# A change to a kernel

A Trainium2 kernel in Tile. Each change is traced through the code before it is run; then its result is given, and at the end why.

## The inputs

From the reference program:

~~~python
D_MODEL = 1024
BATCH = 1
SEQ = 256
DEPTH = 2
N_MIXERS = 4
GROUP_WIDTH = D_MODEL // N_MIXERS
HEAD_DIM = 64
N_HEADS = GROUP_WIDTH // HEAD_DIM
D_FF = ((8 * D_MODEL // 3 + 127) // 128) * 128
CONV_WIDTH = 3
CHUNK = 128
ROPE_BASE = 10000.0
RET_DECAY_EXP0 = 5
RWKV_W_RANK = 32
RWKV_A_RANK = 32
RWKV_G_RANK = 64
RWKV_COLS = 3 * GROUP_WIDTH + 2 * RWKV_W_RANK + 2 * RWKV_A_RANK + RWKV_G_RANK
MLSTM_COLS = 4 * GROUP_WIDTH + 4 * N_HEADS
P_TOTAL = 3 * GROUP_WIDTH + 4 * GROUP_WIDTH + RWKV_COLS + MLSTM_COLS
RMS_EPS = 1e-6
RWKV_GN_EPS = 64e-5
kernel_name = 'hybrid_parallel_mixer_encoder'
_first_inputs = setup_inputs
_narrow_inputs = setup_inputs
~~~

The reference program's inputs, by name, type and shape:

~~~text
x: float32 [1, 256, 1024]
norm_g: float32 [2, 6, 1024]
ffn_w_gate: float32 [2, 2, 1024, 2816]
ffn_w_up: float32 [2, 2, 1024, 2816]
ffn_w_down: float32 [2, 2, 2816, 1024]
w_in: float32 [2, 1024, 3792]
w_out: float32 [2, 1024, 1024]
conv_w: float32 [2, 3, 256]
conv_b: float32 [2, 256]
ret_decay_logit: float32 [2, 2, 4]
rwkv_mu: float32 [2, 960]
rwkv_w0: float32 [2, 2, 256]
rwkv_w2: float32 [2, 2, 32, 256]
rwkv_a0: float32 [2, 2, 256]
rwkv_a2: float32 [2, 2, 32, 256]
rwkv_g2: float32 [2, 64, 256]
rwkv_k_k: float32 [2, 256]
rwkv_k_a: float32 [2, 256]
rwkv_r_k: float32 [2, 4, 64]
rwkv_ln_w: float32 [2, 256]
rwkv_ln_b: float32 [2, 256]
mlstm_i_bias: float32 [2, 2, 4]
mlstm_f_bias: float32 [2, 2, 4]
mlstm_norm_w: float32 [2, 256]
~~~

## The kernel

This version passes the check below. Parts that the changes do not touch are left out, as marked.

~~~python
from contextlib import ExitStack, contextmanager, nullcontext
import numpy as np
import concourse.bass as bass
import concourse.tile as tile
from concourse import mybir
from concourse._compat import with_exitstack
F32 = mybir.dt.float32
F32R = mybir.dt.float32r
BF16 = mybir.dt.bfloat16
AF = mybir.ActivationFunctionType
ALU = mybir.AluOpType
AX = mybir.AxisListType
PSUM = bass.MemoryType.PSUM
P = 128
S = 256
D = 1024
DEPTH = 2
DFF = 2816
NFB = DFF // P
H = 4
HD = 64
L = 64
RMS_EPS = 1e-6
GN_EPS = 64e-5
EMH = 0.6065306597126334
_CSPEC = [
# ... lines 27 to 29 left out
_COFF = {}
# ... lines 31 to 34 left out
NCST = _o
# ... lines 36 to 59 left out
def _rel():
    d = np.arange(384)[None] - np.arange(P)[:, None] - 128
    return np.concatenate([np.maximum(d, 0), np.maximum(-d, 0)], 1).astype(np.float32)
_PSPEC = [
# ... lines 64 to 66 left out
_POFF = {}
# ... lines 68 to 71 left out
NPAR = _o
_Z = {"cb": 0, "cc": 256, "ch": 512, "rq": 768, "rk": 1024, "rv": 1280, "rg": 1536, "zw": 1792,
      "mq": 2752, "mk": 3008, "mv": 3264, "mo": 3520, "mi": 3776, "mf": 3784}
def _rng(a, n):
    return list(range(a, a + n))
def _blocks():
    zw = _Z["zw"]
    wl, al, gl = zw + 768, zw + 832, zw + 896
    b = [_rng(zw + 128 * i, 128) for i in range(6)]
    b.append(_rng(wl, 64) + _rng(al, 32) + _rng(_Z["mi"], 8) + [-1] * 24)
    b.append(_rng(gl, 64) + _rng(al + 32, 32) + _rng(_Z["mf"], 8) + [-1] * 24)
    return b
@with_exitstack
def tile_encoder(ctx: ExitStack, tc: tile.TileContext, x_in, wffn, win, wout, gains, params, idn, cst, rel, out, dbg=None):
    nc = tc.nc
    dbg = dbg or {}
    kp = ctx.enter_context(tc.tile_pool(name="kp", bufs=1))
    rawp = ctx.enter_context(tc.tile_pool(name="rawp", bufs=4))
    wp = ctx.enter_context(tc.tile_pool(name="wp", bufs=8))
    bigp = ctx.enter_context(tc.tile_pool(name="bigp", bufs=1))
    sp = ctx.enter_context(tc.tile_pool(name="sp", bufs=2))
    ps = ctx.enter_context(tc.tile_pool(name="ps", bufs=1, space=PSUM))
    PD, PA, PY = 2, 2, 3
    V, A, G, T = nc.vector, nc.scalar, nc.gpsimd, nc.tensor
    def tt(out, a, b, op, eng=V):
        eng.tensor_tensor(out=out, in0=a, in1=b, op=op)
    def mul(out, a, b, eng=V):
        tt(out, a, b, ALU.mult, eng)
    def add(out, a, b, eng=V):
        tt(out, a, b, ALU.add, eng)
    def sub(out, a, b, eng=V):
        tt(out, a, b, ALU.subtract, eng)
    def ts(out, a, s1, op0, s2=None, op1=None):
        if op1 is None:
            V.tensor_scalar(out=out, in0=a, scalar1=s1, scalar2=None, op0=op0)
        else:
            V.tensor_scalar(out=out, in0=a, scalar1=s1, scalar2=s2, op0=op0, op1=op1)
    def stt(out, a, s, b, op0, op1):
        V.scalar_tensor_tensor(out=out, in0=a, scalar=s, in1=b, op0=op0, op1=op1)
    def act(out, a, f, **kw):
        return A.activation(out, a, f, **kw)
    def red(out, a, op=ALU.add):
        V.tensor_reduce(out=out, in_=a, axis=AX.X, op=op)
    def f(a):
        return a.bitcast(F32)
    def k4(shape, dt=F32, name="k4"):
        return bigp.tile(shape, dt, tag="k4", bufs=13, name=name)
    def m4(shape, dt=F32, name="m4"):
        return bigp.tile(shape, dt, tag="m4", bufs=13, name=name)
    def w4(shape, dt=F32R, name="w4"):
        return wp.tile(shape, dt, tag="w4", name=name)
    def s2(name, shape=(P, 2, S), dt=F32):
        return sp.tile(list(shape), dt, tag="s2", bufs=6, name=name)
    def s1(name, shape=(P, S), dt=F32):
        return sp.tile(list(shape), dt, tag="s1", bufs=4, name=name)
    def a1(name, shape=(P, S), dt=F32):
        return sp.tile(list(shape), dt, tag="a1", bufs=3, name=name)
    def dump(name, ap):
        if name in dbg:
            nc.sync.dma_start(out=dbg[name], in_=ap)
    x = [[kp.tile([P, 512], F32, name=f"x{tk}{h}") for h in range(2)] for tk in range(2)]
    def load_x(tk, h):
        nc.sync.dma_start(out=x[tk][h], in_=x_in[tk * P:(tk + 1) * P, h * 512:(h + 1) * 512])
    ident = kp.tile([P, P], F32, name="ident")
    lg = kp.tile([P, DEPTH, 16], F32, name="lg")
    nhalf = kp.tile([P, 8], F32, name="nhalf")
    G.memset(nhalf, -0.5)
    misc = kp.tile([P, 3], F32, name="misc")
    ones1, gneps, warm = misc[:, 0:1], misc[:, 1:2], misc[:, 2:3]
    G.memset(ones1, 1.0)
    G.memset(gneps, GN_EPS)
    C = kp.tile([P, NCST], F32, name="C")
    pair = kp.tile([P, 8], F32R, name="pair")
    par, dv = {}, {}
    def c_(n):
        o, w = _COFF[n]
        return C[:, o:o + w]
    SB = [[kp.tile([P, 2, 2, L], F32, name=f"SB{d}{i}") for i in range(2)] for d in range(2)]
# ... lines 150 to 152 left out
    def p_(l, n):
        o, w = _POFF[n]
        return par[l][:, o:o + w]
    def load_small(l):
# ... lines 157 to 167 left out
        t = par[l] = sp.tile([P, NPAR], F32, tag="par", bufs=1, name=f"par{l}")
        nc.sync.dma_start(out=t, in_=params[l])
        t = dv[l] = sp.tile([P, 30], F32, tag="dv", bufs=2, name=f"dv{l}")
# ... lines 171 to 177 left out
    def held(*ins):
        with ExitStack() as c:
            for i in ins:
                c.enter_context(tc.issue_after(i.ins))
            yield
    class Stream:
        def __init__(self, dram, name, hold=None, first=False):
            self.hold, self.first = hold or {}, first
            self.dram, self.name, self.i, self.n = dram, name, 0, dram.shape[1] // 1024
            self.raw = None
        def next(self, pool=None):
            r = rawp.tile([P, 1024], F32, tag="raw", name=f"{self.name}raw{self.i}")
            nc.sync.dma_start(out=r, in_=self.dram[:, self.i * 1024:(self.i + 1) * 1024])
            if self.first and self.i == 1:
                load_x(1, 0)
                load_x(1, 1)
            new = pool or (w4, w4)
            hi = new[0]([P, 1024], F32R, name=f"{self.name}hi{self.i}")
            lo = new[1]([P, 1024], F32R, name=f"{self.name}lo{self.i}")
            n = 2 if self.i < SPLITC else 1
            with held(*self.hold.get(self.i, ())):
                for c in range(n):
                    cs = slice(c * 1024 // n, (c + 1) * 1024 // n)
                    act(hi[:, cs], r[:, cs], AF.Copy)
                    sub(lo[:, cs], r[:, cs], f(hi[:, cs]))
            self.i += 1
            return hi, lo
    TERMS = ((0, 0), (0, 1), (1, 0))
    def gain(l, i):
        t = k4([P, D], name=f"gain{l}_{i}")
        nc.scalar.dma_start(out=t, in_=gains[l, i:i + 1, :].broadcast_to([P, D]))
        return t
    def rstd(ms, n, name):
        r = sp.tile([P, 8], F32, tag="rstd", bufs=4, name=name)
        tt(r[:, 0:n], ms, nhalf[:, 0:n], ALU.pow, G)
        return r
    def new_xt(l, i):
        new = m4 if i == 2 else k4
        return [new([P, 2, 2, S], F32R, name=f"XT{l}_{i}{q}") for q in range(4)]
    def xt(XT, k, a):
        return XT[k // 2][:, k % 2, a, :]
    def xt2(XT, k):
        return XT[k // 2][:, k % 2, :, :]
    def norm_t(XT, g, tk, tag, hold=()):
        st = sp.tile([P, 3], F32, tag="st", bufs=4, name="st")
        xg = k4([P, D], name="xg")
        for h in range(2):
            hs = slice(h * 512, (h + 1) * 512)
            jk = sp.tile([P, 512], BF16, tag="jk", bufs=1, name="jk")
# ... lines 227 to 234 left out
        def turn():
            for q in range(2):
                part(q)
            return (scaled, scaled2), ends
        ends = []
        def part(q):
            pt = ps.tile([P, 4, P], F32, tag=tag, bufs={"d": PD, "a": PA, "y": PY}[tag], name="pt")
            for k in range(4):
                T.transpose(pt[:, k, :], xg[:, (q * 4 + k) * P:(q * 4 + k + 1) * P], ident)
            for j in range(2):
                t = XT[2 * q + j]
                hi, src = t[:, :, 0, tk * P:(tk + 1) * P], pt[:, 2 * j:2 * j + 2, :]
                ends[:] = (act(hi, src, AF.Copy),
                           V.tensor_tensor(out=t[:, :, 1, tk * P:(tk + 1) * P], in0=src, in1=f(hi), op=ALU.subtract))
        return turn
    def resid(g, yt, tk, half):
        c = 2.0 if half else 1.0
        st = sp.tile([P, 3], F32, tag="st3", bufs=4, name="st3")
        for h in range(2):
            jk = sp.tile([P, 512], BF16, tag="jk", bufs=1, name="jk")
# ... lines 255 to 263 left out
    def ytiles(name):
        return [[ps.tile([P, 512], F32, tag="a" if a and b and PY < 4 else "y", bufs=PA if a and b and PY < 4 else PY, name=f"{name}_{a}{b}") for b in range(2)] for a in range(2)]
    def rowgemm(yt, hT, wd, tk, first, last):
        for i, (a, b) in enumerate(TERMS):
            for h in range(2):
                T.matmul(yt[h], lhsT=hT[:, a, tk * P:(tk + 1) * P], rhs=wd[b][:, h * 512:(h + 1) * 512],
                         start=first and i == 0, stop=last and i == 2)
    def colgemm_y(dst, w, XT, hold=None):
        n = 0
        for k in range(8):
            for a, b in TERMS:
                with tc.issue_after(hold.ins) if hold and n == 0 else nullcontext():
                    T.matmul(dst, lhsT=w[a][:, k * P:(k + 1) * P], rhs=xt(XT, k, b), start=n == 0, stop=n == 23)
                n += 1
            if k % KD == KD - 1:
                yield 0.32 * KD
    TA, TB, TC, SG = 4, 2, 5, 2
    NPRO, NEPI, SPLITC, WARM, W_FIN, ZW = 3, 7, 4, 8, 4.0, 2
    RATIO, RATIO2, W_PREP, W_INV, GRAIN, R1, R2, WQ, QG, KD = 0.8, 0.6, 4, 12, 0.8, 1.4, 2.2, 0.12, 8, 2
    def ffn(hold, l, j, XT, before2, ahead, after, first, last, mix_next):
        st = Stream(wffn[l, j], f"f{l}{j}_", hold, first)
        ws, hts = {}, {}
        def fetch_ab(fb):
            new = (m4, m4) if fb == 2 or (fb == 1 and hold is None) else None
            ws[fb] = [st.next(new), st.next(new)]
        def fetch_d(fb):
            n = fb - (NFB - NEPI)
            new = (k4, m4)
            if n >= 0 and not last:
                if mix_next:
                    new = (m4, m4) if n < 4 else (k4, m4) if n == 4 else (k4, k4)
                else:
                    new = (k4, m4) if n < 3 else (m4, m4)
            ws[fb].append(st.next(new))
        def new_ht(fb):
            if fb >= NFB - 3:
                hts[fb] = sp.tile([P, 2, S], F32R, tag="d2", bufs=3, name="hT")
            else:
                hts[fb] = s2("hT", dt=F32R)
        def half_block(fb, tk, inside=None):
            wa, wb = ws[fb][:2]
            pg = ps.tile([P, 2, P], F32, tag="d", bufs=PD, name="pgh")
# ... lines 306 to 318 left out
        def half_fin(fb, tk, h):
            ph = ps.tile([P, P], F32, tag="o", bufs=1, name="ph")
            T.transpose(ph, h, ident)
            hT = hts[fb]
            act(hT[:, 0, tk * P:(tk + 1) * P], ph, AF.Copy)
            sub(hT[:, 1, tk * P:(tk + 1) * P], ph, f(hT[:, 0, tk * P:(tk + 1) * P]))
        def block(fb):
            wa, wb = ws[fb][:2]
            gu = []
            for u in range(2):
                pg = ps.tile([P, 2, S], F32, tag="d", bufs=PD, name="pg")
# ... lines 330 to 345 left out
        def rows(fbs, tk):
            for h in range(2):
                for fb in fbs:
                    for i, (a, b) in enumerate(TERMS):
                        ins = T.matmul(y[tk][h], lhsT=hts[fb][:, a, tk * P:(tk + 1) * P], rhs=ws[fb][2][b][:, h * 512:(h + 1) * 512],
                                       start=fb == 0 and i == 0, stop=fb == NFB - 1 and i == 2)
            return ins
# ... lines 353 to 424 left out
    def split_out(dst, src_ps):
        act(dst[:, 0], src_ps, AF.Copy)
        sub(dst[:, 1], src_ps, f(dst[:, 0]))
    def mixers(hold, l, XT, before2, ahead, after):
        st = Stream(win[l], f"i{l}_", hold)
        D_ = dv[l]
        PR = lambda n: p_(l, n)
        def vg(before2):
            pv = [ps.tile([P, 512], F32, tag="d", bufs=PD, name=f"pvg{i}") for i in range(2)]
# ... lines 434 to 444 left out
        def vg_y():
            pv = [ps.tile([P, 512], F32, tag="d", bufs=PD, name=f"pvh{i}") for i in range(2)]
            pvh.extend(pv)
            for j in range(4):
                w = st.next()
                for tk in range(2):
                    for k in (2 * j, 2 * j + 1):
                        for i, (a, b) in enumerate(TERMS):
                            T.matmul(pv[tk], lhsT=xt(XT, k, a)[:, tk * P:(tk + 1) * P],
                                     rhs=w[b][:, (k % 2) * 512:(k % 2 + 1) * 512], start=k == 0 and i == 0, stop=k == 7 and i == 2)
                        yield 0.64
        pvh = []
        pv = vg(before2)
        v1 = sp.tile([P, 2, H, HD + 1], F32, tag="v1", bufs=1, name="v1")
        G.memset(v1[:, :, :, HD:HD + 1], 1.0)
        og = sp.tile([P, 2, 256], F32, tag="og", bufs=1, name="og")
# ... lines 461 to 465 left out
        def new_yt(m):
            yT[m] = (k4 if m == 2 else m4)([P, 2, 2, S], F32R, name=f"yT{l}_{m}")
        zs2 = [k4([P, 4, S], name=f"zs{i}") for i in range(2)]
        def zblock(b, w=None):
            for t in zblock_y(b, w):
                pass
        def zblock_y(b, w=None):
            zb = zs2[b // 4][:, b % 4, :]
            pz = ps.tile([P, 512], F32, tag="d", bufs=PD, name="pz")
            yield from colgemm_y(pz[:, 0:S], w or st.next(), XT)
            zp = sp.tile([P, S + 2], F32, tag="zp", bufs=2, name="zp")
            G.memset(zp[:, 0:1], 0.0)
            G.memset(zp[:, S + 1:S + 2], 0.0)
            act(zp[:, 1:S + 1], pz[:, 0:S], AF.Copy)
            sh = sp.tile([P, S], F32, tag="sh", bufs=2, name="sh")
            add(sh, zp[:, 0:S], zp[:, 2:S + 2], G)
            ts(zb, zp[:, 1:S + 1], D_[:, b:b + 1], ALU.mult)
            stt(zb, sh, D_[:, 8 + b:9 + b], zb, ALU.mult, ALU.add)
        for b in (6, 7, 2, 3):
            zblock(b)
        zr, zk, zv, zg = zs2[0][:, 0:2, :], zs2[0][:, 2:4, :], zs2[1][:, 0:2, :], zs2[1][:, 2:4, :]
        half = [slice(0, 64), slice(64, 128)]
        def headsum(dst, a):
            for tk in range(2):
                for p in range(2):
                    T.matmul(dst[:, tk, 2 * p:2 * p + 2], lhsT=a[:, p, tk * P:(tk + 1) * P], rhs=c_("bd")[:, 0:65:64],
                             start=tk == 0 and p == 0, stop=True, skip_group_check=True)
        def headspread(dst, r):
            for p in range(2):
                for tk in range(2):
                    for h in range(2):
                        T.matmul(dst[half[h], p, tk * P:(tk + 1) * P], lhsT=r[:, tk, 2 * p + h:2 * p + h + 1].broadcast_to([P, 64]),
                                 rhs=ident, start=p == 0 and tk == 0, stop=True, skip_group_check=True)
# ... lines 499 to 501 left out
        r8 = slice(96, 104)
        xf = s1("xf")
        gA, gB = m4([P, 2, 2, S], name="gA"), m4([P, 4, S], name="gB")
        Fw, gT, Mrow, mi, lf = gA[:, 0], gA[:, 1, 0], gB[:, 0:2], gB[:, 2], gB[:, 3]
        G.memset(gT, 0.0)
        MR = sp.tile([P, 2, S], F32R, tag="d2", bufs=3, name="MR")
# ... lines 508 to 516 left out
        def some(n):
            for i in range(n):
                next(z0, None)
        for d in range(2):
            pw = ps.tile([P, 2, S], F32, tag="y", bufs=PY, name="pw")
            pa = ps.tile([P, 2, S], F32, tag="y", bufs=PY, name="pa")
# ... lines 523 to 531 left out
            if d == 0:
                pn = ps.tile([P, 2, 4], F32, tag="y", bufs=PY, name="pn")
                headsum(pn, sq)
                rk = sp.tile([P, 2, 4], F32, tag="rk", bufs=1, name="rk")
# ... lines 536 to 561 left out
        prk = ps.tile([P, 2, S], F32, tag="y", bufs=PY, name="prk")
        headspread(prk, rk)
        kk = s2("kk")
        for p in range(2):
            stt(kk[:, p, :], zk[:, p, :], D_[:, 28 + p:29 + p], prk[:, p, :], ALU.mult, ALU.mult)
        kkn = s2("kkn")
        ts(kkn, kk, -2.0, ALU.mult)
        zw = [st.next() for b in range(2)]
        qw = [st.next((m4, m4)) for b in range(2)]
        ar = [k4([P, 8, 2, L], name=f"ar{d}") for d in range(2)]
        bk = [k4([P, 2, 4, 2, L], name=f"bk{d}") for d in range(2)]
        kd = k4([P, 4, S], name="kd")
        PL = sp.tile([P, 16], F32, tag="PL", bufs=1, name="PL")
        GA, GR = [None, None], [None, None]
        gmask = c_("gmask").rearrange("p (o c) -> p o c", o=1).broadcast_to([P, 4, L])
        for d in range(2):
            E4 = E1.rearrange("p (a n) t -> p a n t", a=4)[:, 2 * d:2 * d + 2]
            ar4 = ar[d].rearrange("p (a n) s t -> p a n s t", a=2)
            def tv(a):
                v = a if d == 0 else a[:, ::-1]
                return v.rearrange("p (n t) -> p n t", t=L)
            for p in range(2):
                dp = 2 * d + p
                ee = e2[:, dp, :].rearrange("p (n t) -> p n t", t=L)
                act(kd[:, dp, :], tha[:, dp, :], AF.Identity, scale=D_[:, 24 + p:25 + p], bias=D_[:, 26 + p:27 + p])
                mul(ar4[:, p, :, 1, :], E4[:, p], tv(zr[:, p, :]), G)
                stt(tha[:, dp, :], tha[:, dp, :], 1.0, kk[:, p, :], ALU.add, ALU.mult)
                mul(bk[d][:, p, :, p, :], ee, tv(tha[:, dp, :]))
                mul(ar4[:, p, :, 0, 1:L], E4[:, p, :, 0:L - 1], tv(kkn[:, p, :])[:, :, 1:L])
                G.tensor_copy(out=ar4[:, p, :, 0, 0:1], in_=tv(kkn[:, p, :])[:, :, 0:1])
                mul(kd[:, dp, :], kd[:, dp, :], zk[:, p, :])
                mul(bk[d][:, p, :, 1 - p, :], ee, tv(kd[:, dp, :]))
        V.tensor_copy(out=PL, in_=E1[:, :, L - 1])
        for b in (4, 5):
            zblock(b, zw[b - 4])
        def finish(o_, gate, m, scale=None):
            sq_ = m4([P, 2, S], name="sq_")
            act(sq_, o_, AF.Square, scale=0.125)
            ms = sp.tile([P, 8], F32, tag="ms8", bufs=2, name="ms8")
            red(ms, sq_.rearrange("p a (h v) -> p (a h) v", v=HD))
            ts(ms, ms, RMS_EPS, ALU.add)
            r = rstd(ms, 8, "r8")
            mul(gate, gate, o_)
            g4 = gate.rearrange("p a (h v) -> p (a h) v", v=HD)
            mul(g4, g4, r.rearrange("p (h o) -> p h o", o=1).broadcast_to([P, 8, HD]))
            yield W_FIN
            pt = ps.tile([P, 2, S], F32, tag="a", bufs=PA, name="ptf")
            for c in range(2):
                for tk in range(2):
                    T.transpose(pt[:, c, tk * P:(tk + 1) * P], gate[:, tk, c * P:(c + 1) * P], ident)
            new_yt(m)
            if scale is None:
                split_out(yT[m], pt)
            else:
                for c in range(2):
                    act(yT[m][:, 0, c, :], pt[:, c, :], AF.Copy, scale=scale[:, c:c + 1])
                    stt(yT[m][:, 1, c, :], pt[:, c, :], scale[:, c:c + 1], f(yT[m][:, 0, c, :]), ALU.mult, ALU.subtract)
        hold = {}
        def rwkv():
            yield W_PREP
            for d in range(2):
                GA[d], GR[d] = k4([P, 2, 8, L], name=f"GA{d}"), k4([P, 2, 8, L], name=f"GR{d}")
                for p in range(2):
                    for h in range(2):
                        hs = slice(64 * h, 64 * h + 64)
                        pg = ps.tile([P, 4, P], F32, tag="y", bufs=PY, name="pgr")
                        for n in range(4):
                            T.matmul(pg[:, n, :], lhsT=bk[d][hs, p, n, :, :].rearrange("p a t -> p (a t)"),
                                     rhs=ar[d][hs, 4 * p + n, :, :].rearrange("p a t -> p (a t)"),
                                     start=n == 0, stop=True, skip_group_check=True)
                            if n % 2:
                                yield 0.44
                        mul(GA[d][:, p, 4 * h:4 * h + 4, :], pg[:, :, 0:L], gmask)
                        act(GR[d][:, p, 4 * h:4 * h + 4, :], pg[:, :, L:2 * L], AF.Copy)
                    for u in range(2):
                        v_ = GR[d][64 * u:64 * u + 64, p]
                        G.affine_select(out=v_, in_=v_, pattern=[[0, 8], [1, L]], compare_op=ALU.is_ge, fill=0.0, base=0,
                                        channel_multiplier=-1)
            vr = s2("vr")
            G.tensor_copy(out=vr, in_=zv[:, :, ::-1])
            UV = [k4([P, 2, 4, 2, L], name=f"UV{d}") for d in range(2)]
            bkT = [k4([P, 2, 4, P], name=f"bkT{d}") for d in range(2)]
            akv = k4([P, 2, 4, 2, L], name="akv")
            for d in range(2):
                vv = zv if d == 0 else vr
                pv_ = ps.tile([P, 2, 2, P], F32, tag="y", bufs=PY, name="pv")
# ... lines 648 to 654 left out
                for p in range(2):
                    pk = ps.tile([P, 4, P], F32, tag="y", bufs=PY, name="pk")
# ... lines 657 to 666 left out
            pb = ps.tile([P, 2, S], F32, tag="y", bufs=PY, name="pb")
# ... lines 668 to 671 left out
            pgt = ps.tile([P, 2, S], F32, tag="y", bufs=PY, name="pgt")
# ... lines 673 to 681 left out
            SI = s2("SI", (P, 16, 2, 16))
            for q in range(4):
                p, b2 = divmod(q, 2)
                qs = slice(32 * q, 32 * q + 32)
                for d in range(2):
                    src = GA[d][qs, p, :, 32 * b2:32 * b2 + 32].rearrange("p s (b t) -> p t b s", b=2)
# ... lines 688 to 691 left out
            SO = s2("SO", (P, 16, 2, 16))
# ... lines 693 to 697 left out
            X = s1("X16", (P, 16, 16))
# ... lines 699 to 712 left out
            G8 = sp.tile([P, 8, 8], F32, tag="G8", bufs=1, name="G8")
            t8 = s2("t8", (P, 8, 8, 8))
            def prod8(dst, a, b):
                mul(t8, a.rearrange("p t (o u) -> p t o u", o=1).broadcast_to([P, 8, 8, 8]),
                    b.rearrange("p u (o j) -> p o j u", o=1).broadcast_to([P, 8, 8, 8]))
                red(dst, t8)
            prod8(G8, A16[:, 8:16, 0:8], Xd[0])
            prod8(X[:, 8:16, 0:8], Xd[1], G8)
            def spread(name, src):
                Xf = s2("Xf", (P, 16, 2, 16))
                mul(Xf, src.rearrange("p t (o u) -> p t o u", o=1).broadcast_to([P, 16, 2, 16]),
                    c_("m01").rearrange("p (o b e) -> p o b e", o=1, e=1).broadcast_to([P, 16, 2, 16]))
                Xs = s2("Xs", (P, 16, 2, 16))
                V.transpose(out=Xs.rearrange("p a b c -> p (a b c)"), in_=Xf.rearrange("p a b c -> p (a b c)"))
                dst = sp.tile([P, 16, 32], F32, tag="d2", bufs=3, name=name)
                A.copy(dst.rearrange("p s (b t) -> p t b s", b=2), Xs)
                return dst
            Dn = spread("Dn", X.rearrange("p a b -> p b a"))
            DT = spread("DT", X)
            def quads():
                for d in range(2):
                    for i in range(8):
                        for q in range(4):
                            yield d, i, q, slice(32 * q, 32 * q + 32), 8 * d + i
            En = sp.tile([P, 16, 32], F32, tag="d2", bufs=3, name="En")
            pe = ps.tile([P, 16, 32], F32, tag="y", bufs=PY, name="pe")
            for d, i, q, qs, s_ in quads():
                b2 = q % 2
                q0 = T.matmul(pe[qs, s_, :], lhsT=GA[d][qs, q // 2, i, 32 * b2:32 * b2 + 32], rhs=Dn[qs, s_, :],
                         start=s_ == 0, stop=True, skip_group_check=True)
                if q == 3 and i % QG == QG - 1:
                    yield WQ * 4 * QG
# ... lines 745 to 749 left out
            pf = ps.tile([P, 16, 32], F32, tag="y", bufs=PY, name="pe3")
# ... lines 751 to 755 left out
            pe = ps.tile([P, 16, 32], F32, tag="y", bufs=PY, name="pe2")
# ... lines 757 to 767 left out
            F_ = sp.tile([P, 16, 32], F32, tag="d2", bufs=3, name="F_")
            pe = ps.tile([P, 16, 32], F32, tag="y", bufs=PY, name="pe4")
            pf = ps.tile([P, 16, 32], F32, tag="y", bufs=PY, name="pe5")
            r0 = [slice(64 * h, 64 * h + 32) for h in range(2)]
            r1 = [slice(64 * h + 32, 64 * h + 64) for h in range(2)]
            for d in range(2):
                for i in range(8):
                    for h in range(2):
                        T.matmul(pe[r1[h], 8 * d + i, :], lhsT=GA[d][r0[h], h, i, 32:64], rhs=D32[r0[h], 8 * d + i, :],
                                 start=d == 0 and i == 0, stop=True, skip_group_check=True)
                        if h and i % QG == QG - 1:
                            yield 0.1 * QG
# ... lines 780 to 790 left out
            for d in range(2):
                pv_ = ps.tile([P, 4, 2, L], F32, tag="y", bufs=PY, name="pakv")
                for n in range(4):
                    for h in range(2):
                        for p in range(2):
                            T.matmul(pv_[half[p], n, h, :], lhsT=GA[d][half[1 - p], p, 4 * h + n, :],
                                     rhs=UV[d][half[1 - p], p, n, h, :], start=n == 0 and h == 0, stop=True, skip_group_check=True)
                    yield 0.32
                with tc.issue_after(last.ins):
                    act(akv[:, d], pv_, AF.Copy)
            oT = ps.tile([P, 2, S], F32, tag="o", bufs=1, name="oT")
            S0 = [None, None]
            for n in range(4):
                for d in range(2):
                    i0 = 8 * d
                    W = akv[:, d, n]
                    if n:
                        pw = ps.tile([P, 2, L], F32, tag="y", bufs=PY, name="pwc")
# ... lines 809 to 812 left out
                        Wn = sp.tile([P, 2, L], F32, tag="W", bufs=2, name="W")
                        add(Wn, pw, W)
                        W = Wn
                    if n < 3:
                        psn = ps.tile([P, 2, 2, L], F32, tag="y", bufs=PY, name="psn")
# ... lines 818 to 823 left out
                    pu = ps.tile([P, 2, L], F32, tag="y", bufs=PY, name="pu")
# ... lines 825 to 841 left out
                    for p in range(2):
                        tn = slice(n * L, (n + 1) * L) if d == 0 else slice((3 - n) * L, (4 - n) * L)
                        rev = slice(None, None, 1 if d == 0 else -1)
                        for h in range(2):
                            T.matmul(oT[half[h], p, tn], lhsT=UV[d][:, p, n, h, :], rhs=GR[d][:, p, 4 * h + n, rev],
                                     start=n == 0 and d == 0 and p == 0, stop=False, skip_group_check=True)
                        if n:
                            for h in range(2):
# ... lines 850 to 858 left out
            pm = ps.tile([P, 2, S], F32, tag="y", bufs=PY, name="pm")
# ... lines 860 to 866 left out
            pv2 = ps.tile([P, 2, 4], F32, tag="y", bufs=PY, name="pv2")
            headsum(pv2, sq2)
            rs = sp.tile([P, 2, 4], F32, tag="rs", bufs=1, name="rs")
# ... lines 870 to 872 left out
            prs = ps.tile([P, 2, S], F32, tag="y", bufs=PY, name="prs")
# ... lines 874 to 880 left out
        mq, rq, rvg = m4([P, 4, S], name="mq"), m4([P, 4, S], name="rq"), m4([P, 2, 2, 256], name="rvg")
        cc = sp.tile([P, 2, 8], F32, tag="cc", bufs=1, name="cc")
        em = sp.tile([P, 2, 8], F32, tag="em", bufs=1, name="em")
        rv, rg = rvg[:, 0], rvg[:, 1]
        def mlstm_in():
            for d in range(2):
                rev = (lambda a: a) if d == 0 else (lambda a: a[:, ::-1])
                Fr, cr, fm = Fw[r8, d, :], gT[32 * d:32 * d + 8, :], gT[64 + 32 * d:72 + 32 * d, :]
                V.tensor_tensor_scan(out=rev(Fr), data0=ones1[r8].broadcast_to([8, S]), data1=rev(lf[r8]), initial=0.0,
                                     op0=ALU.mult, op1=ALU.add)
                sub(cr, mi[r8], Fr)
                V.tensor_tensor_scan(out=rev(Mrow[r8, d, :]), data0=rev(cr), data1=rev(cr), initial=0.0,
                                     op0=ALU.max, op1=ALU.max)
                act(MR[r8, d, :], Mrow[r8, d, :], AF.Copy)
                sub(MR[64:72, d, :], Mrow[r8, d, :], f(MR[r8, d, :]))
                add(fm, Fr, Mrow[r8, d, :])
            for b in range(4):
                pz = ps.tile([P, 512], F32, tag="d", bufs=PD, name="pz")
                yield from colgemm_y(pz[:, 0:S], qw[b] if b < 2 else st.next(), XT)
                act(mq[:, b, :], pz[:, 0:S], AF.Copy)
        def ret_in():
            zcs = []
            for b in range(4):
                pz = ps.tile([P, 512], F32, tag="d", bufs=PD, name="pz")
                for n, t in enumerate(colgemm_y(pz[:, 0:S], st.next(), XT)):
                    yield t
                    if b and n == 1:
                        yield from rotate(b - 1, zcs[b - 1])
                zc = sp.tile([P, S], F32, tag="sh", bufs=2, name="zc")
                act(zc, pz[:, 0:S], AF.Copy)
                zcs.append(zc)
            last_zc.append(zc)
        last_zc = []
        def rotate(b, zc):
            px = ps.tile([P, S], F32, tag="a", bufs=PA, name="px")
            T.matmul(px, lhsT=c_("swap"), rhs=zc, start=True, stop=True)
            yield 0.43
            t1 = a1("t1")
            mul(t1, px, c_("sin"))
            mul(rq[:, b, :], zc, c_("cos"), G)
            add(rq[:, b, :], rq[:, b, :], t1)
        def ret_v():
            for n, t in enumerate(vg_y()):
                yield t
                if n == 1:
                    yield from rotate(3, last_zc[0])
            pv = pvh
            for tk in range(2):
                act(rv[:, tk, :], pv[tk][:, 0:256], AF.Copy)
                act(rg[:, tk, :], pv[tk][:, 256:512], AF.Tanh, scale=0.5)
                ts(rg[:, tk, :], rg[:, tk, :], 0.5, ALU.mult, 0.5, ALU.add)
                mul(rg[:, tk, :], rg[:, tk, :], pv[tk][:, 256:512])
        def mlstm():
# ... lines 934 to 938 left out
            for d in range(2):
                for h in range(H):
                    pm_ = ps.tile([P, S], F32, tag="a", bufs=PA, name="pmb")
# ... lines 942 to 944 left out
                    if j == 0:
                        pc = ps.tile([P, 2, 16], F32, tag="o", bufs=1, name="pc")
# ... lines 947 to 959 left out
            for sk in range(2):
                for hp in range(2):
                    hs = slice(64 * hp, 64 * hp + 64)
                    ps_ = ps.tile([P, 2, S], F32, tag="a", bufs=PA, name="pss")
                    for p in range(2):
                        T.matmul(ps_[:, p, :], lhsT=mq[hs, 2 + p, sk * P:(sk + 1) * P], rhs=mq[hs, p, :],
                                 start=p == 0, stop=True, skip_group_check=True)
                        yield 0.43
# ... lines 968 to 972 left out
            for tk in range(2):
                for d in range(2):
                    po = ps.tile([P, H, HD + 1], F32, tag="a", bufs=PA, name="pom")
# ... lines 976 to 983 left out
                    dn = sp.tile([P, H], F32, tag="dn", bufs=4, name="dn")
# ... lines 985 to 998 left out
        def ret():
# ... lines 1000 to 1010 left out
            for sk in range(2):
                for hp in range(2):
                    hs = slice(64 * hp, 64 * hp + 64)
                    ps_ = ps.tile([P, 2, S], F32, tag="a", bufs=PA, name="psr")
                    for p in range(2):
                        T.matmul(ps_[:, p, :], lhsT=rq[hs, 2 + p, sk * P:(sk + 1) * P], rhs=rq[hs, p, :],
                                 start=p == 0, stop=True, skip_group_check=True)
                        yield 0.43
                    sv = sd[sk].rearrange("p (a b) t -> p a b t", b=2)[:, :, hp, :]
                    stt(sv, ps_, 0.125, dec[hp][:, :, P - sk * P:P - sk * P + S], ALU.mult, ALU.mult)
            sds.extend(sd)
        def ret_o():
            sd = sds
            por = ps.tile([P, 2, H, HD], F32, tag="a", bufs=PA, name="por")
# ... lines 1025 to 1035 left out
        def conv():
            cwp = PR("cw")
            new_yt(0)
            for b in range(2):
                zc = []
                for n in ("cb", "cc"):
                    pz = ps.tile([P, 512], F32, tag="d", bufs=PD, name="pz")
# ... lines 1043 to 1046 left out
                pz = ps.tile([P, 512], F32, tag="d", bufs=PD, name="pz")
                yield from colgemm_y(pz[:, 0:S], st.next(), XT, hold["q"])
                up = sp.tile([P, S + 2], F32, tag="zp", bufs=2, name="up")
# ... lines 1050 to 1052 left out
                yc = sp.tile([P, S], F32, tag="sh", bufs=2, name="yc")
# ... lines 1054 to 1075 left out
        def seq_(*gs):
            for g in gs:
                yield from g
        fill1 = seq_(mlstm_in(), mix(mlstm(), seq_(ret_in(), ret_v()), R1))
        so = Stream(wout[l], f"o{l}_")
        y = [[ps.tile([P, 512], F32, tag=t, bufs=b, name=f"ym{l}_{a}{h}") for h in range(2)]
             for a, (t, b) in enumerate((("d", PD), ("a", PA)))]
        wo = []
        def project():
            for i in range(6):
                wo.append(so.next((w4, w4) if i < 2 else (m4, m4)))
                rowgemm(y[0], yT[(3, 1, 0)[i // 2]][:, :, i % 2, :], wo[i], 0, i == 0, False)
                yield 0.64
            wo.extend([so.next((m4, m4)), so.next((w4, w4))])
        fill2 = seq_(mix(seq_(ret(), ret_o()), conv(), R2), project())
        tm = tf = 0.0
        rest, ratio = fill1, RATIO
        for w in rwkv():
            if w == "gains":
                ahead(1)
                ahead(2)
                continue
# ... lines 1098 to 1109 left out
        def wo_rows(i, tk, h):
            for n, (a, b) in enumerate(TERMS):
                T.matmul(y[tk][h], lhsT=yT[(3, 1, 0, 2)[i // 2]][:, a, i % 2, tk * P:(tk + 1) * P],
                         rhs=wo[i][b][:, h * 512:(h + 1) * 512], start=tk == 1 and i == 0 and n == 0, stop=i == 7 and n == 2)
# ... lines 1114 to 1130 left out
    XT = new_xt(0, 0)
# ... lines 1132 to 1136 left out
    pq = ps.tile([P, 256], F32, tag="o", bufs=1, name="pq")
    z = SB[0][0].rearrange("p a b c -> p (a b c)")
    for i in range(WARM):
        T.matmul(pq, lhsT=z[:, 0:P], rhs=z, start=True, stop=True)
# ... lines 1141 to 1143 left out
    for n, (kind, l, j) in enumerate(seq):
        i = gi[(kind, j)]
        half = kind == "f"
        nxt = seq[n + 1] if n + 1 < len(seq) else None
        box = {}
        def ahead(step, l=l, i=i, nxt=nxt, box=box):
            if step == 1:
                box["g"] = gain(l, i + 1)
                if nxt:
                    box["gn"] = gain(nxt[1], gi[(nxt[0], nxt[2])])
            elif nxt:
                box["XT"] = new_xt(nxt[1], gi[(nxt[0], nxt[2])])
        def after(tk, yt, half=half, nxt=nxt, box=box):
            resid(box["g"], yt, tk, half)
            if nxt:
                return norm_t(box["XT"], box["gn"], tk, "a" if tk else "d" if half else "y")
            else:
                for h in range(2):
                    nc.sync.dma_start(out=out[tk * P:(tk + 1) * P, h * 512:(h + 1) * 512], in_=x[tk][h])
# ... lines 1163 to 1169 left out
        if nxt:
            pend = lambda after=after, y=y: after(1, y[1])
            XT = box["XT"]
        else:
            after(1, y[1])
def _layout(inputs):
# ... lines 1176 to 1184 left out
    def colb(ix):
        return wz[:, :, ix].reshape(DEPTH, 8, P, P).transpose(0, 2, 1, 3).reshape(DEPTH, P, 1024)
    def rowb(c0):
        return w[:, :, c0:c0 + 512].reshape(DEPTH, 8, P, 512).transpose(0, 2, 1, 3).reshape(DEPTH, P, 4096)
# ... lines 1189 to 1196 left out
    par = np.zeros((DEPTH, P, NPAR), np.float32)
    def put(n, a, r0=0):
        o, wd = _POFF[n]
        par[:, r0:r0 + a.shape[1], o:o + wd] = a
    def chan(a):
        return np.moveaxis(a.reshape(DEPTH, -1, P), 1, 2)
# ... lines 1203 to 1225 left out
_ORDER = ["x", "wffn", "win", "wout", "gains", "params", "idn", "cst", "rel"]
def kernel(**inputs):
# ... lines 1228 to 1232 left out
    for name in _ORDER:
        a = np.ascontiguousarray(lay[name])
        arrays[f"in_{name}_dram"] = a
        args.append(nc.dram_tensor(f"in_{name}_dram", a.shape, mybir.dt.from_np(a.dtype), kind="ExternalInput").ap())
    o = nc.dram_tensor("out_0_dram", (S, D), F32, kind="ExternalOutput").ap()
# ... lines 1238 to 1242 left out
~~~

## The check

Each version is built for the chip and then run in the instruction-level simulator with its race detector on. The run must end, and the outputs must be finite and agree with the reference within bounds. A version can fail by a data race, a semaphore race, a deadlock, NaN or inf, wrong values, a read of memory that it has not written, or a refusal by the build. The simulator fills memory that was never written with NaN and refuses most reads of bytes that still belong to an earlier tile. Tile gives a tile its slot at its first write; tiles of one tag take their slots in the order in which the code first writes them, while other ready work may be reordered; a deadlock over slots is found when the kernel is built. The race detector takes semaphore waits and drains, with what follows from them, as order. Queue order serves between TensorE's matmuls and transposes, except in the row-tile case below; on another engine it does not order a compute instruction's write after an earlier compute instruction's read, whatever the distance. It also counts as data races, when nothing orders them, two engines on one PSUM bank and 32-partition quadrant, reads included; two matmuls from different row tiles of one tiling mode into one bank and quadrant; and two Pool instructions in which different Q7 cores both read or both write the same 16 partitions, the cores being counted from each operand's start partition. A wait on an engine's compute instruction covers its earlier compute instructions. Most reads of SBUF or PSUM bytes last written under another tensor's name are refused, padding included.

## Change 1, to the kernel above

~~~diff
--- before.py
+++ after.py
@@ -279,7 +279,7 @@
                 yield 0.32 * KD
     TA, TB, TC, SG = 4, 2, 5, 2
     NPRO, NEPI, SPLITC, WARM, W_FIN, ZW = 3, 7, 4, 8, 4.0, 2
-    RATIO, RATIO2, W_PREP, W_INV, GRAIN, R1, R2, WQ, QG, KD = 0.8, 0.6, 4, 12, 0.8, 1.4, 2.2, 0.12, 8, 2
+    RATIO, RATIO2, W_PREP, W_INV, GRAIN, R1, R2, WQ, QG, KD = 0.8, 0.6, 8, 12, 0.8, 1.4, 2.2, 0.12, 8, 2
     def ffn(hold, l, j, XT, before2, ahead, after, first, last, mix_next):
         st = Stream(wffn[l, j], f"f{l}{j}_", hold, first)
         ws, hts = {}, {}
@@ -473,14 +473,9 @@
             zb = zs2[b // 4][:, b % 4, :]
             pz = ps.tile([P, 512], F32, tag="d", bufs=PD, name="pz")
             yield from colgemm_y(pz[:, 0:S], w or st.next(), XT)
-            zp = sp.tile([P, S + 2], F32, tag="zp", bufs=2, name="zp")
-            G.memset(zp[:, 0:1], 0.0)
-            G.memset(zp[:, S + 1:S + 2], 0.0)
-            act(zp[:, 1:S + 1], pz[:, 0:S], AF.Copy)
-            sh = sp.tile([P, S], F32, tag="sh", bufs=2, name="sh")
-            add(sh, zp[:, 0:S], zp[:, 2:S + 2], G)
-            ts(zb, zp[:, 1:S + 1], D_[:, b:b + 1], ALU.mult)
-            stt(zb, sh, D_[:, 8 + b:9 + b], zb, ALU.mult, ALU.add)
+            act(zb, pz[:, 0:S], AF.Copy, scale=D_[:, b:b + 1])
+            stt(zb[:, 1:S], pz[:, 0:S - 1], D_[:, 8 + b:9 + b], zb[:, 1:S], ALU.mult, ALU.add)
+            stt(zb[:, 0:S - 1], pz[:, 1:S], D_[:, 8 + b:9 + b], zb[:, 0:S - 1], ALU.mult, ALU.add)
         for b in (6, 7, 2, 3):
             zblock(b)
         zr, zk, zv, zg = zs2[0][:, 0:2, :], zs2[0][:, 2:4, :], zs2[1][:, 0:2, :], zs2[1][:, 2:4, :]
@@ -564,16 +559,14 @@
         kk = s2("kk")
         for p in range(2):
             stt(kk[:, p, :], zk[:, p, :], D_[:, 28 + p:29 + p], prk[:, p, :], ALU.mult, ALU.mult)
-        kkn = s2("kkn")
-        ts(kkn, kk, -2.0, ALU.mult)
         zw = [st.next() for b in range(2)]
         qw = [st.next((m4, m4)) for b in range(2)]
         ar = [k4([P, 8, 2, L], name=f"ar{d}") for d in range(2)]
         bk = [k4([P, 2, 4, 2, L], name=f"bk{d}") for d in range(2)]
         kd = k4([P, 4, S], name="kd")
         PL = sp.tile([P, 16], F32, tag="PL", bufs=1, name="PL")
-        GA, GR = [None, None], [None, None]
-        gmask = c_("gmask").rearrange("p (o c) -> p o c", o=1).broadcast_to([P, 4, L])
+        GP = [[None, None], [None, None]]
+        gmask = c_("gmask").rearrange("p (o c) -> p o c", o=1).broadcast_to([P, 8, L])
         for d in range(2):
             E4 = E1.rearrange("p (a n) t -> p a n t", a=4)[:, 2 * d:2 * d + 2]
             ar4 = ar[d].rearrange("p (a n) s t -> p a n s t", a=2)
@@ -584,16 +577,14 @@
                 dp = 2 * d + p
                 ee = e2[:, dp, :].rearrange("p (n t) -> p n t", t=L)
                 act(kd[:, dp, :], tha[:, dp, :], AF.Identity, scale=D_[:, 24 + p:25 + p], bias=D_[:, 26 + p:27 + p])
-                mul(ar4[:, p, :, 1, :], E4[:, p], tv(zr[:, p, :]), G)
                 stt(tha[:, dp, :], tha[:, dp, :], 1.0, kk[:, p, :], ALU.add, ALU.mult)
                 mul(bk[d][:, p, :, p, :], ee, tv(tha[:, dp, :]))
-                mul(ar4[:, p, :, 0, 1:L], E4[:, p, :, 0:L - 1], tv(kkn[:, p, :])[:, :, 1:L])
-                G.tensor_copy(out=ar4[:, p, :, 0, 0:1], in_=tv(kkn[:, p, :])[:, :, 0:1])
+                stt(ar4[:, p, :, 0, 1:L], E4[:, p, :, 0:L - 1], -2.0, tv(kk[:, p, :])[:, :, 1:L], ALU.mult, ALU.mult)
+                ts(ar4[:, p, :, 0, 0:1], tv(kk[:, p, :])[:, :, 0:1], -2.0, ALU.mult)
+                mul(ar4[:, p, :, 1, :], E4[:, p], tv(zr[:, p, :]))
                 mul(kd[:, dp, :], kd[:, dp, :], zk[:, p, :])
                 mul(bk[d][:, p, :, 1 - p, :], ee, tv(kd[:, dp, :]))
         V.tensor_copy(out=PL, in_=E1[:, :, L - 1])
-        for b in (4, 5):
-            zblock(b, zw[b - 4])
         def finish(o_, gate, m, scale=None):
             sq_ = m4([P, 2, S], name="sq_")
             act(sq_, o_, AF.Square, scale=0.125)
@@ -620,23 +611,24 @@
         def rwkv():
             yield W_PREP
             for d in range(2):
-                GA[d], GR[d] = k4([P, 2, 8, L], name=f"GA{d}"), k4([P, 2, 8, L], name=f"GR{d}")
                 for p in range(2):
+                    GP[d][p] = k4([P, 8, 2, L], name=f"GP{d}{p}")
+                    pgs = [ps.tile([P, 4, P], F32, tag="y", bufs=PY, name=f"pgr{h}") for h in range(2)]
+                    for n in range(4):
+                        for h in range(2):
+                            T.matmul(pgs[h][:, n, :], lhsT=bk[d][half[h], p, n, :, :].rearrange("p a t -> p (a t)"),
+                                     rhs=ar[d][half[h], 4 * p + n, :, :].rearrange("p a t -> p (a t)"),
+                                     start=n == 0, stop=True, skip_group_check=True)
+                    yield 0.88
                     for h in range(2):
-                        hs = slice(64 * h, 64 * h + 64)
-                        pg = ps.tile([P, 4, P], F32, tag="y", bufs=PY, name="pgr")
-                        for n in range(4):
-                            T.matmul(pg[:, n, :], lhsT=bk[d][hs, p, n, :, :].rearrange("p a t -> p (a t)"),
-                                     rhs=ar[d][hs, 4 * p + n, :, :].rearrange("p a t -> p (a t)"),
-                                     start=n == 0, stop=True, skip_group_check=True)
-                            if n % 2:
-                                yield 0.44
-                        mul(GA[d][:, p, 4 * h:4 * h + 4, :], pg[:, :, 0:L], gmask)
-                        act(GR[d][:, p, 4 * h:4 * h + 4, :], pg[:, :, L:2 * L], AF.Copy)
+                        act(GP[d][p][:, 4 * h:4 * h + 4].rearrange("p n a t -> p n (a t)"), pgs[h], AF.Copy)
+                    mul(GP[d][p][:, :, 0, :], GP[d][p][:, :, 0, :], gmask)
                     for u in range(2):
-                        v_ = GR[d][64 * u:64 * u + 64, p]
+                        v_ = GP[d][p][64 * u:64 * u + 64, :, 1, :]
                         G.affine_select(out=v_, in_=v_, pattern=[[0, 8], [1, L]], compare_op=ALU.is_ge, fill=0.0, base=0,
                                         channel_multiplier=-1)
+                gates(d)
+            yield "zv"
             vr = s2("vr")
             G.tensor_copy(out=vr, in_=zv[:, :, ::-1])
             UV = [k4([P, 2, 4, 2, L], name=f"UV{d}") for d in range(2)]
@@ -684,7 +676,7 @@
                 p, b2 = divmod(q, 2)
                 qs = slice(32 * q, 32 * q + 32)
                 for d in range(2):
-                    src = GA[d][qs, p, :, 32 * b2:32 * b2 + 32].rearrange("p s (b t) -> p t b s", b=2)
+                    src = GP[d][p][qs, :, 0, 32 * b2:32 * b2 + 32].rearrange("p s (b t) -> p t b s", b=2)
                     if d == 0:
                         A.copy(SI[qs, :, :, 8 * d:8 * d + 8], src)
                     else:
@@ -738,7 +730,7 @@
             pe = ps.tile([P, 16, 32], F32, tag="y", bufs=PY, name="pe")
             for d, i, q, qs, s_ in quads():
                 b2 = q % 2
-                q0 = T.matmul(pe[qs, s_, :], lhsT=GA[d][qs, q // 2, i, 32 * b2:32 * b2 + 32], rhs=Dn[qs, s_, :],
+                q0 = T.matmul(pe[qs, s_, :], lhsT=GP[d][q // 2][qs, i, 0, 32 * b2:32 * b2 + 32], rhs=Dn[qs, s_, :],
                          start=s_ == 0, stop=True, skip_group_check=True)
                 if q == 3 and i % QG == QG - 1:
                     yield WQ * 4 * QG
@@ -773,7 +765,7 @@
             for d in range(2):
                 for i in range(8):
                     for h in range(2):
-                        T.matmul(pe[r1[h], 8 * d + i, :], lhsT=GA[d][r0[h], h, i, 32:64], rhs=D32[r0[h], 8 * d + i, :],
+                        T.matmul(pe[r1[h], 8 * d + i, :], lhsT=GP[d][h][r0[h], i, 0, 32:64], rhs=D32[r0[h], 8 * d + i, :],
                                  start=d == 0 and i == 0, stop=True, skip_group_check=True)
                         if h and i % QG == QG - 1:
                             yield 0.1 * QG
@@ -793,7 +785,7 @@
                 for n in range(4):
                     for h in range(2):
                         for p in range(2):
-                            T.matmul(pv_[half[p], n, h, :], lhsT=GA[d][half[1 - p], p, 4 * h + n, :],
+                            T.matmul(pv_[half[p], n, h, :], lhsT=GP[d][p][half[1 - p], 4 * h + n, 0, :],
                                      rhs=UV[d][half[1 - p], p, n, h, :], start=n == 0 and h == 0, stop=True, skip_group_check=True)
                     yield 0.32
                 with tc.issue_after(last.ins):
@@ -843,7 +835,7 @@
                         tn = slice(n * L, (n + 1) * L) if d == 0 else slice((3 - n) * L, (4 - n) * L)
                         rev = slice(None, None, 1 if d == 0 else -1)
                         for h in range(2):
-                            T.matmul(oT[half[h], p, tn], lhsT=UV[d][:, p, n, h, :], rhs=GR[d][:, p, 4 * h + n, rev],
+                            T.matmul(oT[half[h], p, tn], lhsT=UV[d][:, p, n, h, :], rhs=GP[d][p][:, 4 * h + n, 1, rev],
                                      start=n == 0 and d == 0 and p == 0, stop=False, skip_group_check=True)
                         if n:
                             for h in range(2):
@@ -882,29 +874,41 @@
         cc = sp.tile([P, 2, 8], F32, tag="cc", bufs=1, name="cc")
         em = sp.tile([P, 2, 8], F32, tag="em", bufs=1, name="em")
         rv, rg = rvg[:, 0], rvg[:, 1]
+        def scores(t, sk, name):
+            pq = [ps.tile([P, 2, S], F32, tag="a", bufs=PA, name=f"{name}{hp}") for hp in range(2)]
+            for p in range(2):
+                for hp in range(2):
+                    T.matmul(pq[hp][:, p, :], lhsT=t[half[hp], 2 + p, sk * P:(sk + 1) * P], rhs=t[half[hp], p, :],
+                             start=p == 0, stop=True, skip_group_check=True)
+            yield 0.86
+            return pq
+        def gates(d):
+            rev = (lambda a: a) if d == 0 else (lambda a: a[:, ::-1])
+            Fr, cr, fm = Fw[r8, d, :], gT[32 * d:32 * d + 8, :], gT[64 + 32 * d:72 + 32 * d, :]
+            V.tensor_tensor_scan(out=rev(Fr), data0=ones1[r8].broadcast_to([8, S]), data1=rev(lf[r8]), initial=0.0,
+                                 op0=ALU.mult, op1=ALU.add)
+            sub(cr, mi[r8], Fr)
+            V.tensor_tensor_scan(out=rev(Mrow[r8, d, :]), data0=rev(cr), data1=rev(cr), initial=0.0,
+                                 op0=ALU.max, op1=ALU.max)
+            act(MR[r8, d, :], Mrow[r8, d, :], AF.Copy)
+            sub(MR[64:72, d, :], Mrow[r8, d, :], f(MR[r8, d, :]))
+            add(fm, Fr, Mrow[r8, d, :])
         def mlstm_in():
-            for d in range(2):
-                rev = (lambda a: a) if d == 0 else (lambda a: a[:, ::-1])
-                Fr, cr, fm = Fw[r8, d, :], gT[32 * d:32 * d + 8, :], gT[64 + 32 * d:72 + 32 * d, :]
-                V.tensor_tensor_scan(out=rev(Fr), data0=ones1[r8].broadcast_to([8, S]), data1=rev(lf[r8]), initial=0.0,
-                                     op0=ALU.mult, op1=ALU.add)
-                sub(cr, mi[r8], Fr)
-                V.tensor_tensor_scan(out=rev(Mrow[r8, d, :]), data0=rev(cr), data1=rev(cr), initial=0.0,
-                                     op0=ALU.max, op1=ALU.max)
-                act(MR[r8, d, :], Mrow[r8, d, :], AF.Copy)
-                sub(MR[64:72, d, :], Mrow[r8, d, :], f(MR[r8, d, :]))
-                add(fm, Fr, Mrow[r8, d, :])
             for b in range(4):
                 pz = ps.tile([P, 512], F32, tag="d", bufs=PD, name="pz")
                 yield from colgemm_y(pz[:, 0:S], qw[b] if b < 2 else st.next(), XT)
                 act(mq[:, b, :], pz[:, 0:S], AF.Copy)
+                if b == 1:
+                    for i in range(2):
+                        yield from zblock_y(4 + i, zw[i])
+                    hold["zv"] = True
         def ret_in():
             zcs = []
             for b in range(4):
                 pz = ps.tile([P, 512], F32, tag="d", bufs=PD, name="pz")
                 for n, t in enumerate(colgemm_y(pz[:, 0:S], st.next(), XT)):
                     yield t
-                    if b and n == 1:
+                    if b and n == 2:
                         yield from rotate(b - 1, zcs[b - 1])
                 zc = sp.tile([P, S], F32, tag="sh", bufs=2, name="zc")
                 act(zc, pz[:, 0:S], AF.Copy)
@@ -922,7 +926,7 @@
         def ret_v():
             for n, t in enumerate(vg_y()):
                 yield t
-                if n == 1:
+                if n == 2:
                     yield from rotate(3, last_zc[0])
             pv = pvh
             for tk in range(2):
@@ -958,13 +962,9 @@
                     G.affine_select(out=v_, in_=v_, pattern=[[0, H], [1 if d == 0 else -1, P]], compare_op=ALU.is_ge,
                                     fill=0.0, base=0, channel_multiplier=-1 if d == 0 else 1)
             for sk in range(2):
+                pss = yield from scores(mq, sk, "pss")
                 for hp in range(2):
-                    hs = slice(64 * hp, 64 * hp + 64)
-                    ps_ = ps.tile([P, 2, S], F32, tag="a", bufs=PA, name="pss")
-                    for p in range(2):
-                        T.matmul(ps_[:, p, :], lhsT=mq[hs, 2 + p, sk * P:(sk + 1) * P], rhs=mq[hs, p, :],
-                                 start=p == 0, stop=True, skip_group_check=True)
-                        yield 0.43
+                    ps_ = pss[hp]
                     for d in range(2):
                         t0 = toff[d][sk]
                         wv = wf[d][sk].rearrange("p (a b) t -> p a b t", b=2)[:, :, hp, :]
@@ -1009,13 +1009,9 @@
                 act(dec[hp], dec[hp], AF.Exp)
             sd = [m4([P, H, S], name=f"sd{sk}") for sk in range(2)]
             for sk in range(2):
+                psr = yield from scores(rq, sk, "psr")
                 for hp in range(2):
-                    hs = slice(64 * hp, 64 * hp + 64)
-                    ps_ = ps.tile([P, 2, S], F32, tag="a", bufs=PA, name="psr")
-                    for p in range(2):
-                        T.matmul(ps_[:, p, :], lhsT=rq[hs, 2 + p, sk * P:(sk + 1) * P], rhs=rq[hs, p, :],
-                                 start=p == 0, stop=True, skip_group_check=True)
-                        yield 0.43
+                    ps_ = psr[hp]
                     sv = sd[sk].rearrange("p (a b) t -> p a b t", b=2)[:, :, hp, :]
                     stt(sv, ps_, 0.125, dec[hp][:, :, P - sk * P:P - sk * P + S], ALU.mult, ALU.mult)
             sds.extend(sd)
@@ -1094,6 +1090,10 @@
             if w == "gains":
                 ahead(1)
                 ahead(2)
+                continue
+            if w == "zv":
+                while "zv" not in hold:
+                    tf += next(rest)
                 continue
             if w == "quads":
                 for t in rest:
~~~

### Trace

1. The diff, in order.
- `W_PREP` goes from 4 to 8: fill pacing only.
- `zblock_y` drops `zp` and `sh`; one ACT copy and two `stt` now read `pz` (tag "d") and write `zb`.
- `kkn` (tag s2) is gone; `ar4` is now written by V alone, the two Pool writes gone.
- `GA`/`GR` become four `GP[d][p]` tiles of `[P, 8, 2, L]` (tag k4); `gmask` is broadcast to 8.
- `zblock` 4 and 5 move into `mlstm_in`.
- The pg matmuls alternate over two "y" tiles, and `gates(d)` now runs inside `rwkv`, followed by `yield "zv"`.
- Five readers of GA/GR are re-indexed.
- `scores` issues two "a" tiles alternately, for `mq` and for `rq`.
- `rotate` is called at n == 2, and the driver handles "zv".

2. Does the filter in `zblock_y` keep its values? Before: zb = z[t]·D[b] + (z[t-1]+z[t+1])·D[8+b], with zero ends. Now ACT writes all 256 columns of `zb` as z·D[b]. `stt(zb[:, 1:S], pz[:, 0:S - 1], ...)` adds the left neighbour for t = 1..255, and the second `stt` the right one for t = 0..254. Column 0 gets only z[1] and column 255 only z[254], so the zero pads are reproduced.

3. Are those operands legal and ordered? `pz` is the single PSUM input of each `stt`; `zb` and the scalar are SBUF from partition 0. An ACT Copy with a `[P,1]` scale already stands in `finish`. ACT and V both read one bank of `pz`, which the Trainium skill's PSUM page counts as a collision if simultaneous. However, each `stt` reads the `zb` bytes the step before wrote, so ACT precedes V by data, and Tile emits that wait. Each output lies on the same addresses as its `in1`, so the in-place form is elementwise. `up` in conv still uses tag "zp"; its fill lines are left out, but it is its own tile, and the check refuses bytes of another name.

4. `ar4`. Position 0 for t = 1..63 is E4[t-1]·(-2)·kk[t], and t = 0 is -2·kk[0]; both equal the former product with `kkn = -2·kk`. Position 1 is E4·zr. All of `[.., 0:2, 0:64]` is written before the pg matmuls. `kk` is read by these and by the `tha` `stt` of the same loop, so its s2 slot lives about as long as before. The Pool writers of `ar` vanish, and their waits are replaced by Tile's from V.

5. GP layout. A pg matmul output for n has 128 columns (a t), a=0 from `ar` position 0. `act(GP[d][p][:, 4 * h:4 * h + 4].rearrange(...), pgs[h])` puts it at index 4h+n, a, t. First trip d=0, p=0, h=0 fills indices 0..3; h=1 fills 4..7; the last trip, d=1, p=1, h=1, fills 4..7 of GP11. Old GA[:, p, 4h+n, t] is now GP[p][:, 4h+n, 0, t] and old GR is a=1. The SI source `[qs, :, 0, 32 * b2:...]` is [32, 8, 32] as before. The `pe` uses index i with p = q // 2, and pe4 uses p = h as before; `pakv` uses 4h+n, and the oT rhs uses a=1 with `rev`. All agree. The mask is a V multiply in place on a=0 over 8 blocks, and the Pool select covers `[64, 8, 64]` on a=1: disjoint bytes. Both wait for the ACT write.

6. PSUM for pg: each `[P, 4, P]` tile is 2048 bytes, one bank. Row tile 0 writes `pgs[0]` and row tile 64 writes `pgs[1]`, two live tiles, hence two banks. `start=n == 0` is per bank. With PY = 3 the next trip's second tile reuses a slot used by the other row tile; the release waits for ACT's read, which waits for the old matmuls, so queue order across row tiles is not relied on. No yield lies between the first writes of the pair, and the fill takes no "y" slot visibly.

7. Slots of k4 (13). Visible holders after preparation: zs 2, ar 2, bk 2, kd 1. Old: GA0 and GR0, then GA1 and GR1. New: GP00, GP01, then GP10, GP11. The count once each d is prepared is the same: two, then four.

8. Who writes `zv` before `vr` reads it? After `yield "zv"` the driver runs `while "zv" not in hold: tf += next(rest)`. `rest` is `fill1`, headed by `mlstm_in`, and `hold` is the dict made by `hold = {}` in `mixers`, shared by the closures. `hold["zv"] = True` follows the completion of both `zblock_y`, including their last `stt`. So the write is traced before the read. The values yielded are floats, so the sum holds. Blocks 4 and 5 go to `zs2[1][:, 0:2]`, which is `zv`.

9. Weights. `zw` holds 4 of 8 w4 slots until the zblocks; `qw` is in m4. The next w4 demand is `st.next()` at b=2, after both zblocks are traced. The stream order zw, qw, then b=2 is unchanged. Tag "d" tiles are taken one after another within the fill.

10. Could `mlstm` read the gates before `gates(1)` writes them? `mlstm_in` yields four times 0.64 for each of 6 gemms: 15.36. `gates(1)` runs when rwkv has yielded 8 + 4·0.88 = 11.52. The pacing lines are left out. If the fill target is 11.52·0.8 it is 9.2; if divided by 0.8 it is 14.4, reached at the 23rd yield, 14.72. Either way `mlstm` has not begun, for that needs a 25th `next`. The margin is thin in the second reading but holds.

11. MR in tag d2 (3 slots): written by `gates(0)`, before Dn and DT in code order. En is a fourth d2 tile and needs MR's release, as before. Does the new order alter that? The "quads" branch opens with `for t in rest:`; its body is left out. MR's readers in `mlstm` still come from the same `fill1`, and nothing new takes a d2 slot.

12. Inputs of `gates`: `lf` and `mi` are filled in the code ahead of rwkv, earlier than its first trip. `sub(MR[64:72], Mrow[r8], MR[r8])` has both inputs from partition 96.

13. `scores`: two "a" tiles, PA = 2, filled alternately by row tiles 0 and 64 in two banks, each with `start=p == 0`; p=1 writes other columns with cleared bits. Can a held pair deadlock with `px`? During the 0.86 yield `rotate` may trace a `px` matmul that waits for a slot. The consumers of `pss` run on V and need earlier factors, not `px`, so the release comes. For `rq`, the fill beside it is conv, on tag "d". All four reads of `rq` blocks follow `rotate(3)`, traced in `ret_v`.

14. `rotate` at n == 2: `colgemm_y` gives n = 0..3, so it is called once per b; `vg_y` yields more. `zc` (tag sh, two slots) is read before the next-but-one is written.

15. Names: `half`, `gates` and `scores` are bound before the generators run. Any use of GA, GR or `kkn` in omitted lines cannot be seen; every printed one is converted.

16. Weighing: no printed line shows a fault. The riskiest new access is the `vr` read of `zv`, closed by `while "zv" not in hold`; next is the gates order, closed by the 15.36 count. The forecast is a pass, with doubt left for slot order in omitted lines.

Verdict before the run: it passes the check (chance of passing: 77 in 100).

### Result

The version passed the check. It also gave the right result on a Trainium2 chip.

## Why change 1 passed

A near version read memory that it had not written, or went out of bounds:

~~~text
RuntimeError: Attempt to read data for sbuf tensor zs1_2064 (id: 342) accessed memory that's potentially conflicting with
  - XT0_02_96 (line 118, id: 22)
~~~

From that version to this one:

~~~diff
--- before.py
+++ after.py
@@ -629,4 +629,5 @@
                                         channel_multiplier=-1)
                 gates(d)
+            yield "zv"
             vr = s2("vr")
             G.tensor_copy(out=vr, in_=zv[:, :, ::-1])
@@ -901,4 +902,5 @@
                     for i in range(2):
                         yield from zblock_y(4 + i, zw[i])
+                    hold["zv"] = True
         def ret_in():
             zcs = []
@@ -1090,4 +1092,8 @@
                 ahead(2)
                 continue
+            if w == "zv":
+                while "zv" not in hold:
+                    tf += next(rest)
+                continue
             if w == "quads":
                 for t in rest:
~~~

The riskiest place is `zv`, that is `zs2[1][:, 0:2, :]`. In the earlier kernel `for b in (4, 5): zblock(b, zw[b - 4])` wrote it ahead of `rwkv`. Now its writes sit in `mlstm_in`, a generator advanced by the paced fill, while `vr` and the `vv = zv` case read it in `rwkv`. Tile takes its dependencies from code order, so the writes must be traced before the reads.

At `yield "zv"` the driver runs `while "zv" not in hold: tf += next(rest)`. `hold["zv"] = True` stands after both `zblock_y` calls, so all their writes are traced by then, whatever the pacing.

The near version lacked exactly these three pieces. Blocks 6 and 7 had already given `zs1` its slot by writing its other half, but at least part of the `zv` half still carried bytes of `XT0_02`. A read of `zs1` was therefore refused; the reader is likely the `vr` copy, since the message names tensors and no instruction. The counts fit: `rwkv` has yielded 8 + 4·0.88 = 11.52 there, and the zblocks end only after 16 fill yields of 0.64, or 10.24, block 5's writes being traced at the 17th `next`. A target of 11.52·0.8 = 9.216 would stop short, though the pacing lines are left out.

The deciding rule, that most reads of bytes last written under another tensor's name are refused, is the check's, confirmed by the message.

The trace in hindsight. The forecast was right. Step 8 decided it: `while "zv" not in hold` with `hold["zv"] = True` after both zblocks, the very lines whose absence broke the near version. Recounted: 24 yields of 0.64 make 15.36, the 23rd reaches 14.72, and 8 + 3.52 = 11.52.

Step 10 guessed at unprinted pacing, step 11 at the "quads" body, and step 12 placed the filling of `lf` and `mi` in left-out lines. The pass settles these doubts for this build: the gates precede their readers, and the d2 and k4 slots form no cycle.

To carry over. When a producer moves from straight-line code into an interleaved generator, check that the consumer's generator forces the producer's last write to be traced before the first read, by an explicit flag and not by pacing numbers.
